# A change to a kernel

A Trainium2 kernel in Tile. Each change is traced through the code before it is run; then its result is given, and at the end why.

## The inputs

From the reference program:

~~~python
D_MODEL = 1024
BATCH = 1
SEQ = 1024
DEPTH = 1
MIX_WIDTH = D_MODEL
HG_HEADS = 4
HG_DK = 128
HG_DV = 128
HG_KEY_WIDTH = HG_HEADS * HG_DK
HG_VAL_WIDTH = HG_HEADS * HG_DV
HG_CHUNK = 64
ATT_HEADS = 8
ATT_KV_HEADS = 2
ATT_GROUP = ATT_HEADS // ATT_KV_HEADS
ATT_HD = 64
ATT_Q_WIDTH = ATT_HEADS * ATT_HD
ATT_KV_WIDTH = ATT_KV_HEADS * ATT_HD
WINDOW = 128
ATT_BLOCK = 128
HG_COLS = 2 * HG_KEY_WIDTH + 2 * HG_VAL_WIDTH
ATT_COLS = ATT_Q_WIDTH + 2 * ATT_KV_WIDTH
IN_COLS = HG_COLS + ATT_COLS
D_FF = 2816
CONV_W = 3
EPS = 1e-6
POOL_WINDOWS = (2, 4, 8, 16)
N_POOL_GROUPS = len(POOL_WINDOWS)
POOL_GROUP_DIM = D_MODEL // 8
POOL_W = N_POOL_GROUPS * POOL_GROUP_DIM
FOX_HEADS = 8
FOX_HEAD_DIM = 64
FOX_W = FOX_HEADS * FOX_HEAD_DIM
Q_BLOCK = 128
OFF_POOL = 0
OFF_Q = OFF_POOL + POOL_W
OFF_K = OFF_Q + FOX_W
OFF_V = OFF_K + FOX_W
OFF_F = OFF_V + FOX_W
OFF_GP = OFF_F + FOX_HEADS
OFF_GF = OFF_GP + D_MODEL
IN_W = OFF_GF + D_MODEL
N_MEM = 256
X_HEADS = 4
def setup_inputs(seed=0):
    out = dict(first_inputs(seed))
    for name, value in second_inputs(seed + 1).items():
        if name != "x":
            out[name + "_2"] = value
    return out
def setup_inputs(seed=0):
    import zlib
    import numpy as np
    out = dict(_drawn_inputs(seed))
    spreads = {}
    factors = {'b_attn': 3.208,
     'hg_norm_w': 4.715,
     'sinks': 8.0,
     'norm_ffn_w': 3.562,
     'conv_b': 4.933,
     'conv_b_2': 8.0}
    for name, (base, spread) in spreads.items():
        noise = np.random.default_rng([zlib.crc32(name.encode()), seed]).standard_normal(out[name].shape)
        drawn = base * np.exp(spread * noise) if base else spread * noise
        out[name] = __import__('jax').numpy.asarray(drawn.astype(out[name].dtype))
    for name, factor in factors.items():
        out[name] = (out[name] * factor).astype(out[name].dtype)
    return out
~~~

## The kernel

This version passes the check below. Parts that the changes do not touch are left out, as marked.

~~~python
from contextlib import ExitStack
import numpy as np
import concourse.bass as bass
import concourse.tile as tile
from concourse import mybir
F32 = mybir.dt.float32
F32R = mybir.dt.float32r
BF16 = mybir.dt.bfloat16
U8 = mybir.dt.uint8
AF = mybir.ActivationFunctionType
ALU = mybir.AluOpType
AX = mybir.AxisListType
# ... lines 13 to 16 left out
DFF = 2816
NFF = DFF // P
# ... lines 19 to 30 left out
def shape_constants():
    ident = np.eye(P, dtype=np.float32)
    q = np.arange(P)[:, None]
    kk = np.arange(2 * P)[None, :]
    dist = q + P - kk
    band = np.where((dist >= 0) & (dist < P), 0.0, NEG).astype(np.float32)
    causal = np.where(np.arange(P)[None, :] <= q, 0.0, NEG).astype(np.float32)
    reset = np.ones((P, 512), np.float32)
    reset[:, ::P] = 0.0
    cnt = np.zeros((P, 4, 16), np.float32)
    for g, w in enumerate((2, 4, 8, 16)):
        cnt[:, g, :] = (1.0 / np.minimum(np.arange(16) + 1, w)).astype(np.float32)
    f = np.concatenate([ident, band, causal, reset, cnt.reshape(P, 64)], axis=1)
    masks = []
    s = np.arange(P)
    for half in LEVELS:
        seg = s // (2 * half)
        first = (s % (2 * half)) < half
        m = np.zeros((P, 64), np.float32)
        for c in range(64):
            m[:, c] = (seg == c // half) & first
        masks.append(m)
    masks.append(np.eye(P, dtype=np.float32))
    return np.ascontiguousarray(f), np.ascontiguousarray(np.concatenate(masks, axis=1))
CF_ID, CF_BAND, CF_CAUS, CF_RST, CF_CNT = 0, 128, 384, 512, 1024
CF_N = 1088
PAIRED = (0, 1, 2, 4, 5, 3, 6, 7)
HEAD, NPAIR, TAIL = 2, 8, 4
GATES = (range(0, 3), range(3, 7), range(7, 10), range(10, 16))
class Build:
    def __init__(self, ctx, tc, A, dbg=None):
        self.tc, self.nc, self.A, self.ctx = tc, tc.nc, A, ctx
        self.dbg = dbg or {}
        self.PE, self.V, self.ACT, self.SP = tc.nc.tensor, tc.nc.vector, tc.nc.scalar, tc.nc.sync
        self.units = []
        self.n_load = self.n_split = self.n_take = 0
        self.raw = {}
        self.hl = {}
        self.n_hl = 5
        self.n_raw = 4
        self.SA = 1
        self.n_any = 0
        self.wd = {}
        self.hid_done = [0, 0]
    def unit(self, shape, src, dest=None, ready=None, pair=False):
        self.units.append(dict(shape=shape, src=src, dest=dest, ready=ready, pair=pair))
    def unit_b(self, ap, c0, pair=False):
        self.unit((8, P), lambda t: [(t, ap[:, c0:c0 + P].rearrange("(k p) c -> p k c", p=P))], pair=pair)
    def unit_a(self, ap, k0, c0, nk=2, nc_=512, dest=None):
        self.unit(
            (nk, nc_),
            lambda t: [(t, ap[k0 * P:(k0 + nk) * P, c0:c0 + nc_].rearrange("(k p) c -> p k c", p=P))],
            dest,
        )
    def pump(self):
        while True:
            self.loads()
            if self.n_split >= min(self.n_load, self.n_take + self.SA):
                return
            u = self.units[self.n_split]
            a, c = u["shape"]
            if u["pair"]:
                return
            if u["dest"] is not None:
                name, i = u["dest"]
                if not hasattr(self, name):
                    return
                hi, lo = getattr(self, name)(i)
            else:
                hi, lo = self.hl_tile(a, c)
            self.split(hi, lo, self.raw.pop(self.n_split))
            self.hl[self.n_split] = (hi, lo)
            self.n_split += 1
    def hl_tile(self, a, c):
        hl = self.hl_p.tile([P, 2, a, c], F32R, tag="hl", name="hl")
        return hl[:, 0], hl[:, 1]
    def split(self, hi, lo, t):
        if len(hi.shape) == 4:
            t = t.rearrange("p (c k) t -> p c k t", c=2)
        self.ACT.copy(hi, t)
        self.V.tensor_tensor(out=lo, in0=t, in1=hi.bitcast(F32), op=ALU.subtract)
    def take_pair(self):
        V = self.V
# ... lines 114 to 124 stand in the diff
        x = self.hl_tile(8, P)
        self.split(*x, r1)
        op.update(S1=part(x, lo4), A22=part(x, hi4))
        s2 = self.nrm.tile([P, 4, P], F32, tag="gbc", name="s2", bufs=2)
        sub(s2, r1[:, hi4], r0[:, lo4])
        op["S2"] = self.hl_tile(4, P)
        self.split(*op["S2"], s2)
        sub(r0[:, hi4], r0[:, hi4], s2)
# ... lines 133 to 142 stand in the diff
            if u["ready"] is not None and not u["ready"]():
                return
            a, c = u["shape"]
            t = self.raw_p.tile([P, a, c], F32, tag="raw", name="raw")
            for dst, src in u["src"](t):
                self.SP.dma_start(out=dst, in_=src)
            self.raw[self.n_load] = t
            self.n_load += 1
    def take(self, n=1, ahead=None):
        self.SA = n
        self.pump()
        assert self.n_split >= self.n_take + n, "unit isn't ready"
        r = [self.hl.pop(self.n_take + i) for i in range(n)]
        self.n_take += n
        self.SA = self.n_hl - n if ahead is None else ahead
        self.pump()
        return r[0] if n == 1 else r
    def mm3(self, ps, lhs, rhs, start, stop):
        self.PE.matmul(ps, lhs[0], rhs[0], start=start, stop=False)
        self.PE.matmul(ps, lhs[0], rhs[1], start=False, stop=False)
        self.PE.matmul(ps, lhs[1], rhs[0], start=False, stop=stop)
    def ps(self, name="mm"):
        return self.psm.tile([P, 512], F32, tag="mm", name=name, bufs=3)
    def ps_any(self):
        self.n_any += 1
        return (self.ps, self.pa, self.ps, self.po, self.ps, self.pa)[self.n_any % 6]()
    def pa(self):
        return self.psx.tile([P, 512], F32, tag="pa", name="pa")
    def po(self):
        return self.psm.tile([P, 512], F32, tag="po", name="po", bufs=1)
    def pt(self):
        return self.psx.tile([P, 512], F32, tag="pt", name="pt")
    def form_b(self, hl, rhs, evac, kts=range(8), halves=(0, 1), col=slice(None)):
        for half in halves:
            ps = self.ps()
            kl = list(kts)
            for i, kt in enumerate(kl):
                self.mm3(ps, (hl[0][:, kt, col], hl[1][:, kt, col]), rhs(kt, half), i == 0, i == len(kl) - 1)
            evac(half, ps)
            yield 650.0 * len(kl)
    def rstd(self, ss, n, scale, w, ss2=None):
        G = self.nc.gpsimd
        t = n.tile([P, 4], F32, tag="rt", name="rt")[:, :w]
        y = n.tile([P, 4], F32, tag="ry", name="ry")[:, :w]
        if ss2 is not None:
            G.tensor_tensor(out=ss, in0=ss, in1=ss2, op=ALU.add)
        G.tensor_scalar(out=t, in0=ss, scalar1=scale, scalar2=EPS, op0=ALU.mult, op1=ALU.add)
        G.tensor_tensor(out=y, in0=t, in1=self.mhalf[:, :w], op=ALU.pow)
        return y
    def gvec(self, name, row=0):
        t = self.nrm.tile([P, D], F32, tag="gbc", name="gbc", bufs=2)
        a = self.A[name]
        a = a if len(a.shape) == 2 else a.rearrange("(o d) -> o d", o=1)
        self.SP.dma_start(out=t, in_=a[row:row + 1, :].to_broadcast([P, D]))
        return t
    def norm_a(self, src):
        junk = self.nrm.tile([P, D], BF16, tag="junk", name="junk", bufs=1)
        ss = self.nrm.tile([P, 4], F32, tag="ss", name="ss")
        self.ACT.activation(junk, src, AF.Square, accum_out=ss[:, 0:1])
        return src, self.rstd(ss[:, 0:1], self.nrm, 1.0 / D, 1)
    def norm_a2(self, pss):
        ss = self.nrm.tile([P, 4], F32, tag="ss", name="ss")
        for n, ps in enumerate(pss):
            junk = self.nrm.tile([P, D], BF16, tag="junk", name="junk", bufs=1)
            self.ACT.activation(junk[:, :512], ps, AF.Square, accum_out=ss[:, n:n + 1])
        return pss, self.rstd(ss[:, 0:1], self.nrm, 1.0 / D, 1, ss[:, 1:2])
    def norm_b(self, n, g, out=None):
        src, inv = n
        if out is None:
            out = self.nrm.tile([P, D], F32, tag="xt", name="xt", bufs=2)
        parts = [(src, slice(0, D))] if not isinstance(src, list) else [(p, slice(512 * i, 512 * i + 512)) for i, p in enumerate(src)]
        for p, sl in parts:
            self.V.scalar_tensor_tensor(out=out[:, sl], in0=p, scalar=inv, in1=g[:, sl], op0=ALU.mult, op1=ALU.mult)
        return out
    def stages(self, fs, g=None, lag=0, sink=None, order=range(NT)):
        vals, wait = {}, []
        act = [None, None]
        def fm():
            tt, n = wait.pop(0)
            if sink:
# ... lines 223 to 227 left out
        def cb(at, first=None):
# ... lines 229 to 232 left out
            for i, f in reversed(list(enumerate(fs))):
                if 0 <= at - i < NT:
                    tt = order[at - i]
                    vals[at - i] = f(tt, vals.get(at - i))
                    if g is not None and i == len(fs) - 1:
                        wait.append((tt, vals[at - i]))
# ... lines 239 to 244 left out
    def to_fm(self, xt, hl, t0, n=P):
        for g in range(2):
            pt = self.pa() if g else self.pt()
# ... lines 248 to 252 left out
            self.ACT.copy(hi, v)
# ... lines 254 to 274 left out
    def form_a(self, hls, lhs, evac, tts=range(NT), nk=2, bank=None):
        n = len(hls) * nk
        for tt in tts:
            ps = (bank or self.ps)()
# ... lines 279 to 282 left out
            yield 650.0 * n
# ... lines 284 to 289 left out
        self.raw_p = ctx.enter_context(tc.tile_pool(name="raw", bufs=self.n_raw))
        self.hl_p = ctx.enter_context(tc.tile_pool(name="hl", bufs=self.n_hl))
# ... lines 292 to 294 left out
        self.psm = ctx.enter_context(tc.tile_pool(name="psm", bufs=4, space=bass.MemoryType.PSUM))
        self.psx = ctx.enter_context(tc.tile_pool(name="psx", bufs=2, space=bass.MemoryType.PSUM))
# ... lines 297 to 308 left out
            self.nrm = self.nrm_es.enter_context(self.tc.tile_pool(name="nrm", bufs=10))
# ... lines 310 to 314 left out
    def merge(self, main, side, ratio):
        m = s = 0.0
        m_on = s_on = True
        while m_on or s_on:
            if m_on and (not s_on or s >= m * ratio):
                try:
                    m += next(main)
                except StopIteration:
                    m_on = False
            else:
                try:
                    s += next(side)
                except StopIteration:
                    s_on = False
    def setup(self):
# ... lines 330 to 357 left out
        self.hid_d = [dr(f"hid{i}_d", [NFF, P, S]) for i in range(2)]
# ... lines 359 to 425 left out
    def plan(self):
# ... lines 427 to 439 left out
        for j in range(4):
            def src(t, j=j):
                r = []
                for kv in range(2):
                    c0 = 2048 + kv * 256 + j * 64
                    r.append((t[:, :, kv * 64:kv * 64 + 64], w_in[:, c0:c0 + 64].rearrange("(k p) c -> p k c", p=P)))
# ... lines 446 to 459 left out
        for n in range(2):
            for k in range(2):
                def src(t, n=n, k=k):
                    r = []
                    for kv in range(2):
                        r0 = 512 + kv * 256 + 2 * k * 64
                        r.append((
# ... lines 467 to 494 left out
            self.unit(
                (8, P),
                lambda t, i=i: [
                    (t[:, 0:4, :], wp[:, i * P:(i + 1) * P].rearrange("(k p) c -> p k c", p=P)),
                    (t[:, 4:8, :], wf[:, i * P:(i + 1) * P].rearrange("(k p) c -> p k c", p=P)),
                ],
            )
        wm = A["w_mix_out_2"][0]
        for n in range(2):
            for k in range(4):
                self.unit_a(wm, 2 * k, 512 * n, dest=("wres", k) if n else None)
        wq = A["w_xq_2"][0]
        for i in range(4):
            self.unit_b(wq, P * i)
        wx = A["w_xo_2"][0]
        for n in range(2):
            for k in range(2):
                self.unit_a(wx, 2 * k, 512 * n)
        self.ffn_units(A["w_up_2"][0], 0, A["w_up_2"][0], DFF, A["w_down_2"][0], 1)
    def ffn_units(self, wg, g0, wu, u0, wd, n):
        for i in range(NFF // 2):
            for w, c0 in ((wg, g0), (wu, u0)):
                for j in range(2):
                    self.unit_b(w, c0 + P * (2 * i + j), pair=True)
        self.wd[n] = wd
        for k0, m, dest in ((0, HEAD, False), (NFF - TAIL, TAIL, True)):
            for i in range(k0, k0 + m):
                self.unit((1, S), lambda t, i=i: [(t[:, 0, :], wd[i * P:(i + 1) * P, :])])
            for i in range(k0, k0 + m):
                self.unit(
                    (1, S), lambda t, i=i: [(t[:, 0, :], self.hid_d[n][i])], dest=("hid_tile", i) if dest else None,
                    ready=lambda i=i: self.hid_done[n] > i,
                )
    def ffn_enter(self, old):
        self.ta_es = ExitStack()
        ta = self.ta_es.enter_context(self.tc.tile_pool(name="ta", bufs=1))
        self.arena = self.act_p.tile([P, 8, S], F32, tag="act", name="arena")
        self.n_arena = 6
        t = ta.tile([P, 3, 4, 2, 4, P], F32R, name="ta")
        self.B = dict(
            B11=t[:, 0], B21=t[:, 1], T1=t[:, 2], T4=old[:, 0:4], B22=old[:, 4:8],
        )
    def ffn_sink(self, tt, xt):
        ACT, V, B = self.ACT, self.V, self.B
        s = tt % 4
        raw = self.arena[:, 0:4, :].rearrange("p a (b k c) -> p (a b) k c", b=2, k=4)
        rb = raw[:, s], raw[:, 4 + s]
        def put(name, v, s=s):
            hi, lo = B[name][:, s, 0], B[name][:, s, 1]
            ACT.copy(hi, v)
            V.tensor_tensor(out=lo, in0=v, in1=hi.bitcast(F32), op=ALU.subtract)
        pts = []
        for g in range(2):
            pt = self.pa() if g else self.pt()
            for k in range(4):
                self.PE.transpose(pt[:, k * P:(k + 1) * P], xt[:, (4 * g + k) * P:(4 * g + k + 1) * P], self.ident)
            v = pt.rearrange("p (k t) -> p k t", k=4)
            pts.append(v)
            if tt < 4:
                put(("B11", "B21")[g], v)
                ACT.copy(rb[g], v)
        if tt >= 4:
            t1 = xt.rearrange("p (a k c) -> p a k c", a=2, k=4)
            t3 = self.arena[:, 4:6, :].rearrange("p a (b k c) -> p (a b) k c", b=2, k=4)
            sub = lambda o, a, b: V.tensor_tensor(out=o, in0=a, in1=b, op=ALU.subtract)
            sub(t1[:, 0], pts[0], rb[0])
            put("T1", t1[:, 0])
            ACT.copy(t1[:, 1], pts[0])
            sub(t3[:, s], pts[1], t1[:, 1])
            put("B22", pts[1])
            V.tensor_tensor(out=rb[0], in0=t3[:, s], in1=rb[0], op=ALU.add)
            sub(rb[1], rb[1], rb[0])
            put("T4", rb[1])
            if tt == NT - 1:
                for name, v in (("T2", raw), ("T3", t3)):
                    B[name] = self.hs_p.tile([P, 4, 2, 4, P], F32R, tag="hs", name=name)
                    for i in range(4):
                        put(name, v[:, i], i)
    def ffn_up(self, n, conv_w, conv_b, fn, conv_u, nff):
        ACT, V, SP = self.ACT, self.V, self.SP
# ... lines 575 to 583 stand in the diff
                    kt == 0, kt == 3,
                )
            return ps
# ... lines 587 to 597 stand in the diff
            add(c21, prod(op["S3"], "T3"), c12)
            add(c12, p5, c12)
            add(c22, p5, c21)
            add(c21, prod(op["A22"], "T4"), c21)
            add(c12, prod(op["S4"], "B22"), c12)
            return z0, z1
        def conv(z, i):
            w = [conv_w[:, w_ * nff + i:w_ * nff + i + 1] for w_ in range(3)]
            c = slot()
            ACT.activation(c, z, AF.Identity, scale=w[2], bias=conv_b[:, i:i + 1])
            for sh in (1, 2):
# ... lines 609 to 619 stand in the diff
                    gs[k] = conv(z[k], i + k)
                    ACT.activation(gs[k], gs[k], fn)
                else:
                    u = conv(z[k], nff // 2 + i + k) if conv_u else z[k]
                    V.tensor_tensor(out=gs[k], in0=u, in1=gs[k], op=ALU.mult)
                    SP.dma_start(out=self.hid_d[n][i + k], in_=gs[k])
                    self.hid_done[n] = i + k + 1
    def ffn_down(self, n, acc, before, cb, res=None):
        ACT, V, SP, wd, hid = self.ACT, self.V, self.SP, self.wd[n], self.hid_d[n]
        self.ta_es.close()
        es = ExitStack()
        up = es.enter_context(self.tc.tile_pool(name="ua", bufs=1))
        ua = up.tile([P, 4, 6, 512], F32, name="ua")
        ub = [self.act_p.tile([P, 16, 512], F32, tag="act", name="ub") for _ in range(2)]
        pl = [t[:, 6 * i:6 * i + 6, :] for t in ub for i in range(2)] + [ua[:, i] for i in range(4)]
        tmp = ub[0][:, 12:16, :]
        h0, h1 = slice(0, 512), slice(512, 1024)
        def rows(ap, kt, nk=1):
            return ap[kt * P:(kt + nk) * P]
        def load(k, j):
            t, kb = pl[j], HEAD + 2 * j
            if k == 0:
                SP.dma_start(out=t[:, 0:2, :], in_=rows(wd, kb, 2)[:, h1].rearrange("(k p) c -> p k c", p=P))
                SP.dma_start(out=t[:, 3:5, :].rearrange("p a c -> p (a c)"), in_=hid[kb + 1])
            elif k == 1:
                SP.dma_start(out=t[:, 2, :], in_=rows(wd, kb + 1)[:, h0])
                SP.dma_start(out=t[:, 5, :], in_=hid[kb][:, h1])
            else:
                SP.dma_start(out=t[:, 2, :], in_=rows(wd, kb)[:, h0])
                SP.dma_start(out=t[:, 3, :], in_=hid[kb][:, h0])
        def sub(t, o, a, b, op=ALU.subtract):
            V.tensor_tensor(out=t[:, o, :], in0=t[:, a, :], in1=t[:, b, :], op=op)
        def operands(i, t):
            if i == 0:
                sub(t, 1, 1, 0, ALU.add)
                sub(t, 4, 4, 3)
            elif i == 2:
                sub(t, 1, 1, 2)
                sub(t, 4, 5, 4)
            elif i == 3:
                sub(t, 2, 0, 1)
                sub(t, 3, 4, 3)
            elif i == 5:
                sub(t, 4, 3, 4)
            elif i == 6:
                sub(t, 1, 2, 1)
            p, q = ((1, 4), (2, 3), (1, 4), (2, 3), (2, 3), (0, 4), (1, 5))[i]
            hl = self.hl_tile(2, 512)
            self.split(*hl, t[:, p:q + 1:q - p, :])
            return hl
        add = lambda o, a, b: V.tensor_tensor(out=o, in0=a, in1=b, op=ALU.add)
        def evac(i, s, ps):
            c11, c21 = acc(s)[:, h0], acc(s)[:, h1]
            c12, c22 = acc(4 + s)[:, h0], acc(4 + s)[:, h1]
            t = tmp[:, s]
            if i == 0:
                add(c12, ps, c12)
                add(c22, ps, c22)
            elif i == 1:
                ACT.copy(t, ps)
                add(c11, ps, c11)
            elif i == 2:
                add(t, ps, t)
                add(c12, t, c12)
            elif i == 3:
                add(t, ps, t)
                add(c21, t, c21)
                add(c22, t, c22)
            else:
                c = (c11, c21, c12)[i - 4]
                add(c, ps, c)
        def plain(nk, hd, w, evac, cb):
            for tt in range(NT):
                for nn in range(2):
                    ps = self.ps_any()
                    for k in range(nk):
                        lhs = tuple(x[:, 0, tt * P:(tt + 1) * P] for x in hd[k])
                        r = tuple(x[:, 0, nn * 512:(nn + 1) * 512] for x in w[k])
                        self.mm3(ps, lhs, r, k == 0, k == nk - 1)
                    evac(acc(tt)[:, nn * 512:(nn + 1) * 512], ps)
# ... lines 700 to 704 left out
        plain(HEAD, u[HEAD:], u[:HEAD], ACT.copy, lambda tt: None)
        if res is not None:
            for tt in range(NT):
                x = self.nrm.tile([P, D], F32, tag="xt", name="x", bufs=2)
                SP.dma_start(out=x, in_=rows(res, tt))
                V.tensor_tensor(out=acc(tt), in0=acc(tt), in1=x, op=ALU.add)
        for i in range(7):
            banks = [f() for f in ((self.ps, self.ps, self.ps, self.po) if i % 2 == 0 else (self.pa, self.pa, self.pt, self.pt))]
# ... lines 713 to 731 left out
    def block1(self):
# ... lines 733 to 783 left out
        def ev_v(tt, ps):
            t = ev.tile([P, 512], F32, tag="ev", name="ev")
            ACT.copy(t, ps)
# ... lines 787 to 795 left out
        def att():
            yield from self.form_a(self.take(4), lhs, ev_gate)
            for j in range(4):
# ... lines 799 to 803 left out
                yield from self.form_b(hl, rhs, evq)
            ba = self.v["b_attn"]
            def evk(half, ps):
                sl = slice(half * 512, half * 512 + 512)
                for a in range(2):
# ... lines 809 to 812 left out
                    ACT.copy(ak[a][o, sl], hi.bitcast(F32))
            yield from self.form_b(self.take(), rhs, evk)
            def evv(half, ps):
# ... lines 816 to 820 left out
                ACT.copy(av[:, half * 4:half * 4 + 4, :], pt.rearrange("p (i d) -> p i d", i=4))
            yield from self.form_b(self.take(), rhs, evv)
        vals = self.form_a(self.take(4), lhs, ev_v)
        next(vals)
        next(vals)
        def main():
            yield from vals
            yield from att()
# ... lines 829 to 841 left out
        def wout(t, cb=None):
# ... lines 843 to 846 left out
            for at, tt in enumerate(PAIRED if cb else range(NT)):
                for n in range(2):
# ... lines 849 to 851 left out
                    yield from self.form_a(hls_[2 * n:2 * n + 2], lhs_, evw, tts=(tt,))
# ... lines 853 to 864 left out
        self.ffn_up(0, self.v["conv_w"], self.v["conv_b"], AF.Silu, False, NFF)
# ... lines 866 to 870 left out
    def hgrn(self, hg, kg, bg, S_st, scT):
        ACT, V, SP, PE = self.ACT, self.V, self.SP, self.PE
        H = range(4)
        st = {}
        def load(c):
# ... lines 876 to 881 left out
            st[c] = dict(q=q, v=v, k=kg[:, :, sl], b=bg[:, :, sl])
        def prep_state(c):
            d = st[c]
# ... lines 885 to 896 left out
        def prep_level(c, l):
            d = st[c]
# ... lines 899 to 911 left out
        def scores(c, l):
            d = st[c]
            half = LEVELS[l]
            ns = 64 // half
            x = d.pop(("x", l))
            pa = self.pa()
            if half >= 32:
                for i in range(ns):
                    r = slice(i * 2 * half, i * 2 * half + half)
                    t = slice(r.stop, r.stop + half)
                    for h in H:
                        PE.matmul(pa[r, h * half:(h + 1) * half], x[:, h, r], x[:, h, t], start=True, stop=True)
                    ACT.copy(scT[r, :, t], pa[r, :4 * half].rearrange("p (h t) -> p h t", h=4))
                return
            for h in H:
                t = x[:, h, :].rearrange("p (s w r) -> p s w r", s=ns, w=2)[:, :, 1, :]
                for i in range(2):
                    r = slice(64 * i, 64 * i + 64)
                    PE.matmul(pa[r, h * 32:h * 32 + 32], x[:, h, r], t[:, ns // 2 * i:ns // 2 * (i + 1), :], start=True, stop=True)
            for i in range(2):
# ... lines 932 to 934 left out
                V.copy_predicated(out=o, mask=m, data=pa[r, :128].rearrange("p (h s r) -> p h s r", h=4, s=ns // 2))
        def diag(c):
            d = st[c]
            pa = self.pa()
            for i in range(2):
                r = slice(64 * i, 64 * i + 64)
                for h in H:
                    PE.matmul(pa[r, h * 64:h * 64 + 64], d["k"][:, h, r], d["q"][:, h, r], start=True, stop=True)
            for i in range(2):
                r = slice(64 * i, 64 * i + 64)
                V.copy_predicated(
                    out=scT[r, :, r], mask=self.dmask[r, None, r].to_broadcast([64, 4, 64]),
                    data=pa[r, :256].rearrange("p (h t) -> p h t", h=4),
                )
        def keys_tm(c):
            d = st[c]
# ... lines 951 to 954 left out
            ACT.copy(t, pt.rearrange("p (h t) -> p h t", h=4))
            d["kT"] = t
        def state(c):
            d = st[c]
            pa = self.pa()
            for h in H:
                PE.matmul(pa[:, h * P:(h + 1) * P], d["kT"][:, h, :], d["v"][:, h, :], start=True, stop=True)
            new, old = S_st[:, (c + 1) % 2], S_st[:, c % 2]
            if c == 0:
                V.tensor_copy(new, pa.rearrange("p (h t) -> p h t", h=4))
            else:
                for h in H:
                    V.scalar_tensor_tensor(out=new[:, h, :], in0=old[:, h, :], scalar=d["dec"][:, h, :], in1=pa[:, h * P:(h + 1) * P], op0=ALU.mult, op1=ALU.add)
        def outputs(c):
            d = st[c]
            pa = self.po()
            for h in H:
                o = pa[:, h * P:(h + 1) * P]
# ... lines 973 to 976 left out
            ACT.copy(o, pa.rearrange("p (h d) -> p h d", h=4))
            d["o"] = o
        def finish(c):
            d = st[c]
# ... lines 981 to 990 left out
        def finish2(c):
            d = st[c]
# ... lines 993 to 995 left out
        def store(c, direct=None):
            d = st.pop(c)
# ... lines 998 to 1001 left out
            if direct is not None:
                hi, lo = direct[:, 0], direct[:, 1]
                ACT.copy(hi, v)
                V.tensor_tensor(out=lo, in0=v, in1=hi.bitcast(F32), op=ALU.subtract)
                return
            t = hg.tile([P, 4, P], F32, tag="of", name="of", bufs=1)
            ACT.copy(t, v)
# ... lines 1009 to 1012 left out
        yield 0.0
        prep_level(0, 1)
        yield 0.0
        for c in range(NT):
            if c + 1 < NT:
                load(c + 1)
            for l in range(7):
# ... lines 1020 to 1025 left out
                elif l in (1, 4) and "r" in st.get(e, ()):
                    finish2(e)
                elif l in (2, 5) and "r" in st.get(e, ()):
# ... lines 1029 to 1032 left out
                yield 880.0
# ... lines 1034 to 1037 left out
            yield 1300.0
# ... lines 1039 to 1042 left out
            yield 2600.0
        for e in range(ended[0], NT):
            while e not in self.gates_done:
                yield 100.0
# ... lines 1047 to 1051 left out
    def swa(self, sw, ak, av, mix):
        ACT, V, SP, PE = self.ACT, self.V, self.SP, self.PE
        st = {}
        def load(n):
# ... lines 1056 to 1058 left out
            for a in range(2):
                r, o = slice(64 * a, 64 * a + 64), slice(64 - 64 * a, 128 - 64 * a)
                q = sw.tile([P, 4, P], F32R, tag=f"qs{a}", name="qs")
                ACT.copy(q[r], t[r])
                V.tensor_tensor(out=q[o], in0=t[r], in1=q[r].bitcast(F32), op=ALU.subtract)
                qs.append(q)
            return qs
        def scores(n, kv):
            if kv == 0:
                st["q", n] = load(n)
            q = st["q", n][kv]
# ... lines 1070 to 1075 left out
            for jj in range(2):
                pa = self.pa()
                for j2 in range(2):
                    j = jj * 2 + j2
                    o = pa[:, j2 * 256:j2 * 256 + nk]
                    PE.matmul(o, q[:, j, :], ak[kv][:, k0:k0 + nk], start=True, stop=False)
                    PE.matmul(o, q[r, j, :], ak[2][r, k0:k0 + nk], start=False, stop=True)
                for j2 in range(2):
                    j = jj * 2 + j2
                    V.tensor_tensor_reduce(
                        out=p[:, j, :nk], in0=pa[:, j2 * 256:j2 * 256 + nk], in1=self.band[:, 2 * P - nk:], scale=1.0,
# ... lines 1087 to 1098 left out
            st["p", n, kv] = (p, nk)
        def turn(n, kv):
            p, nk = st.pop(("p", n, kv))
            ts = []
            for kb_ in range(nk // P):
# ... lines 1104 to 1107 left out
                if kb_ == 0:
                    ACT.copy(t, pt)
                else:
                    V.tensor_copy(t, pt)
                ts.append(t)
            st["t", n, kv] = ts
        def pv(n):
            ts = [st.pop(("t", n, kv)) for kv in range(2)]
            pa = self.po()
            k0 = max(0, n - 1)
            nb = len(ts[0])
            for i in range(nb):
                for kv in range(2):
                    r = slice(kv * 64, kv * 64 + 64)
                    PE.matmul(pa[r, :], av[:, k0 + i, r], ts[kv][i], start=i == 0, stop=i == nb - 1)
            o = pa.rearrange("p (j t) -> p j t", j=4)
            hi, lo = mix[:, n, 0], mix[:, n, 1]
            ACT.copy(hi, o)
# ... lines 1126 to 1128 left out
        for i in range(N + 3):
            if i < N:
                scores(*steps[i])
                yield 900.0
            if 1 <= i <= N:
                turn(*steps[i - 1])
                yield 900.0
            if i >= 3 and i % 2 == 1:
                pv((i - 3) // 2)
                yield 2000.0
    def end1(self):
# ... lines 1140 to 1142 left out
        def before():
# ... lines 1144 to 1146 left out
                m = self.nrm.tile([P, D], F32, tag="xt", name="mem", bufs=2)
# ... lines 1148 to 1153 left out
            g1.append(self.gvec("final_norm_w"))
            g2.append(self.gvec("mix_pre_g_2"))
# ... lines 1156 to 1162 left out
        def cb(tt):
            if not cbs:
                c, self.flush2, self.act2 = self.stages([lambda tt, _: self.norm_a(self.h(tt)), s1], g2[0], 0)
                cbs.append(c)
            cbs[0](tt)
        return before, cb
    def block2(self):
# ... lines 1170 to 1196 left out
        def pool_mix(g):
            for half in range(2):
                sl = slice(half * 512, half * 512 + 512)
                ps = self.pa()
# ... lines 1201 to 1204 left out
        for g in range(4):
            ua[g] = p1.tile([P, S], F32, tag="u", name="u")
            def evu(half, ps, g=g):
                ACT.copy(ua[g][:, half * 512:half * 512 + 512], ps)
# ... lines 1209 to 1237 left out
        def evv(tt, ps):
            v = ps.rearrange("p (h d) -> p h d", h=8)
            hi, lo = vs[:, tt, :, 0:64], vs[:, tt, :, 64:128]
            ACT.copy(hi, v)
# ... lines 1242 to 1244 left out
        slots = [0]
# ... lines 1246 to 1249 left out
        def pair(i):
# ... lines 1251 to 1260 left out
            def evk(half, ps):
                sl = slice(half * 512, half * 512 + 512)
                for a in range(2):
                    hi = ks[a][R[a], sl]
                    ACT.copy(hi, ps[R[a]])
                    V.tensor_tensor(out=kl[R[a], sl], in0=ps[R[a]], in1=hi.bitcast(F32), op=ALU.subtract)
                    ACT.copy(ks[a][R[1 - a], sl], ps[R[a]])
            yield from self.form_b(self.take(), rhs, evq)
            yield from self.form_b(self.take(), rhs, evk)
            st_qk[i] = qs, ks, kl
        st_qk = {}
        def gates(js):
            for i in js:
                def evg(half, ps, i=i):
                    t = fx.tile([P, 512], F32, tag="ge", name="ge")
                    ACT.copy(t, ps)
                    ACT.dma_start(out=self.gates_d[i][:, half * 512:half * 512 + 512], in_=t)
                yield from self.form_b(self.take(), rhs, evg)
        self.drain(pair(0))
        for i in range(4):
            def main(i=i):
                yield from gates(GATES[i])
                if i < 3:
                    yield from pair(i + 1)
            self.merge(main(), self.fox(fx, st_qk.pop(i), vs, i), 0.55)
# ... lines 1286 to 1299 left out
        for n in range(16 + LAG):
            i, half = n // 2, n % 2
            if n < 16:
# ... lines 1303 to 1307 left out
                for j in range(2):
# ... lines 1309 to 1311 left out
                    gg.append(t)
# ... lines 1313 to 1317 left out
            if n >= LAG:
                n -= LAG
                i, half = n // 2, n % 2
                def evf(half, ps, g=gs.pop(n), i=i):
# ... lines 1322 to 1324 left out
                    ACT.copy(hi, g[0])
# ... lines 1326 to 1346 left out
        self.ffn_up(1, self.v["conv_w_2"], self.v["conv_b_2"], AF.Gelu_apprx_tanh, True, 2 * NFF)
# ... lines 1348 to 1357 left out
        self.ffn_down(1, acc, lambda: gp.append(self.gvec("ffn_post_g_2")), cb)
        flush()
    def out_a(self, lhs, hls, nk, cb, order=range(NT)):
        n = len(hls) // 2
        for at, tt in enumerate(order):
            pss = []
            for i in range(2):
                bank = self.po if (2 * at + i) % 4 == 3 else self.ps
                self.drain(self.form_a(hls[i * n:(i + 1) * n], lhs, lambda tt, ps: pss.append(ps), tts=(tt,), nk=nk, bank=bank))
# ... lines 1367 to 1381 left out
    def kv_mem(self, p1):
        ACT = self.ACT
        mh = self.memh
        for i in range(4):
# ... lines 1386 to 1390 left out
            ACT.copy(t[:, :256], ps[:, :256])
            ACT.dma_start(out=self.km_d[i], in_=t[:, :256])
        hls = self.take(4)
        def ev(tt, ps):
            t = p1.tile([P, 512], F32, tag="kve", name="kve")
            ACT.copy(t, ps)
# ... lines 1397 to 1399 left out
    def fox(self, fx, qk, vs, i):
        ACT, V, SP, PE = self.ACT, self.V, self.SP, self.PE
        qs, ks, kl = qk
        st = {}
        def scores(hh, qb):
            if qb == 0:
                t = fx.tile([P, S], F32, tag="nc", name="nc", bufs=1)
                SP.dma_start(out=t, in_=self.nc_d[2 * i + hh:2 * i + hh + 1, :].to_broadcast([P, S]))
                st["nc", hh] = t
            ncb = st["nc", hh]
# ... lines 1410 to 1414 left out
            for b in range((nk + 511) // 512):
# ... lines 1416 to 1418 left out
                pa = self.pa()
                PE.matmul(pa[:, :n], qs[hh][:, qsl], ks[hh][:, sl], start=True, stop=False)
                PE.matmul(pa[:, :n], qs[hh][r, qsl], kl[r, sl], start=False, stop=not diag)
                if diag:
                    PE.matmul(pa[:, n - P:n], self.identb, self.causb, start=False, stop=True)
                V.tensor_tensor_reduce(
                    out=p[:, sl], in0=pa[:, :n], in1=ncb[:, sl], scale=1.0,
# ... lines 1426 to 1432 left out
            st["p", hh, qb] = p
        def out(hh, g):
            ps = [st.pop(("p", hh, 2 * g + j)) for j in range(2)]
            po = self.po()
            nb = 2 * g + 2
            for c in range(g + 1):
# ... lines 1439 to 1441 left out
                for kb in (2 * c, 2 * c + 1):
                    js = (0, 1) if kb < nb - 1 else (1,)
                    cols.append((kb, w, js[0] * P))
# ... lines 1445 to 1448 left out
                ACT.copy(t[:, 0, :w], pt[:, :w])
                V.tensor_tensor(out=t[:, 1, :w], in0=pt[:, :w], in1=t[:, 0, :w].bitcast(F32), op=ALU.subtract)
                for kb, w0, o0 in cols:
                    n = 2 * P - o0
                    for a in range(2):
                        PE.matmul(
                            po[:, o0:2 * P], vs[:, kb, 2 * i + hh, :], t[:, a, w0:w0 + n],
                            start=kb == 0 and a == 0, stop=kb == nb - 1 and a == 1,
                        )
                yield 110.0 * (w // P) + 440.0
            r = slice(hh * 64, hh * 64 + 64)
            og = fx.tile([P, 2, 2 * P], F32, tag="og", name="og", bufs=1)
            ACT.copy(og[r, 0], po[64:128, :2 * P])
            V.tensor_tensor(out=og[r, 1], in0=po[0:64, :2 * P], in1=og[r, 0], op=ALU.add)
            SP.dma_start(out=self.br_d[4 + i][r, g * 2 * P:(g + 1) * 2 * P], in_=og[r, 1])
        steps = [(hh, g) for hh in range(2) for g in range(4)]
        for n in range(len(steps) + 1):
            if n < len(steps):
                hh, g = steps[n]
                for j in range(2):
                    scores(hh, 2 * g + j)
                    yield 110.0 * (2 * g + j + 1)
            if n:
                yield from out(*steps[n - 1])
    def cross(self, xa, act):
# ... lines 1474 to 1480 left out
        st = {}
        def scores(h, half):
            p = xa.tile([P, 4, 256], F32, tag="p", name="p")
            m = xa.tile([P, 2, 4], F32, tag="m", name="m")
            for a in range(2):
                pa = self.pa()
                for b in range(2):
                    t0 = half * 512 + (2 * a + b) * P
                    PE.matmul(pa[:, b * 256:b * 256 + 256], q[:, h, t0:t0 + P], km[:, h, :], start=True, stop=True)
                V.tensor_reduce(out=m[:, 0, 2 * a:2 * a + 2], in_=pa.rearrange("p (b k) -> p b k", b=2), op=ALU.max, axis=AX.X, negate=True)
                for b in range(2):
                    j = 2 * a + b
                    ACT.activation(p[:, j, :], pa[:, b * 256:b * 256 + 256], AF.Exp, bias=m[:, 0, j:j + 1], accum_out=m[:, 1, j:j + 1])
            st["p", h, half] = p, m
        def turn(h, half):
            p, m = st.pop(("p", h, half))
# ... lines 1497 to 1500 left out
            for b in range(2):
# ... lines 1502 to 1506 left out
                else:
                    ACT.copy(t[:, b, :], pt)
            st["t", h, half] = t
        def pv(h, half):
            t = st.pop(("t", h, half))
            if "o" not in st:
                st["o"] = self.tiled()
            po = self.po()
            for b in range(2):
                PE.matmul(po, vm[:, b, h * P:(h + 1) * P], t[:, b, :], start=b == 0, stop=b == 1)
            hi, lo = (st["o"][:, 4 * half:4 * half + 4, a, h, :] for a in range(2))
            po = po.rearrange("p (s t) -> p s t", s=4)
            ACT.copy(hi, po)
            V.tensor_tensor(out=lo, in0=po, in1=hi.bitcast(F32), op=ALU.subtract)
# ... lines 1521 to 1534 left out
        return st["o"]
# ... lines 1536 to 1553 left out
~~~

## The check

Each version is built for the chip and then run in the instruction-level simulator with its race detector on. The run must end, and the outputs must be finite and agree with the reference within bounds. A version can fail by a data race, a semaphore race, a deadlock, NaN or inf, wrong values, a read of memory that it has not written, or a refusal by the build. The simulator fills memory that was never written with NaN and refuses most reads of bytes that still belong to an earlier tile. Tile gives a tile its slot at its first write; tiles of one tag take their slots in the order in which the code first writes them, while other ready work may be reordered; a deadlock over slots is found when the kernel is built.

## Change 1, to the kernel above

~~~diff
--- before.py
+++ after.py
@@ -114,11 +114,14 @@
         self.loads()
         assert self.n_split == self.n_take and self.n_load >= self.n_take + 2 and self.units[self.n_take]["pair"]
         r0, r1 = (self.raw.pop(self.n_take + i) for i in range(2))
+        self.n_take += 2
+        self.n_split += 2
         lo4, hi4 = slice(0, 4), slice(4, 8)
         part = lambda hl, sl: (hl[0][:, sl, :], hl[1][:, sl, :])
         x = self.hl_tile(8, P)
         self.split(*x, r0)
         op = dict(A11=part(x, lo4), A12=part(x, hi4))
+        yield op
         sub = lambda o, a, b: V.tensor_tensor(out=o, in0=a, in1=b, op=ALU.subtract)
         sub(r0[:, lo4], r0[:, lo4], r1[:, lo4])
         V.tensor_tensor(out=r1[:, lo4], in0=r1[:, lo4], in1=r1[:, hi4], op=ALU.add)
@@ -133,10 +136,8 @@
         x = self.hl_tile(8, P)
         self.split(*x, r0)
         op.update(S3=part(x, lo4), S4=part(x, hi4))
-        self.n_take += 2
-        self.n_split += 2
         self.loads()
-        return op
+        yield
     def loads(self):
         while self.n_load < min(len(self.units), self.n_split + self.n_raw):
             u = self.units[self.n_load]
@@ -575,9 +576,9 @@
         def slot():
             self.n_arena += 1
             return self.arena[:, (self.n_arena - 1) % 8, :]
-        def prod(op, b):
+        def prod(op, b, bank=None):
             b = self.B[b]
-            ps = self.ps_any()
+            ps = (bank or self.ps_any)()
             for kt in range(4):
                 self.mm3(
                     ps, (op[0][:, kt, :], op[1][:, kt, :]), (b[:, :, 0, kt, :], b[:, :, 1, kt, :]),
@@ -587,11 +588,15 @@
         def add(o, ps, z):
             V.tensor_tensor(out=o, in0=ps, in1=z, op=ALU.add)
         h0, h1 = slice(0, 512), slice(512, 1024)
-        def products(op):
+        def begin(bank=(None, None)):
+            g = self.take_pair()
+            op = next(g)
             z0, z1 = slot(), slot()
+            ACT.copy(z0[:, h0], prod(op["A11"], "B11", bank[0]))
+            return g, op, prod(op["A12"], "B21", bank[1]), z0, z1
+        def products(st):
+            g, op, p2, z0, z1 = st
             c11, c12, c21, c22 = z0[:, h0], z0[:, h1], z1[:, h0], z1[:, h1]
-            ACT.copy(c11, prod(op["A11"], "B11"))
-            p2 = prod(op["A12"], "B21")
             p5 = prod(op["S1"], "T1")
             add(c12, prod(op["S2"], "T2"), c11)
             add(c11, p2, c11)
@@ -609,11 +614,16 @@
                 V.scalar_tensor_tensor(out=c[:, sh:], in0=z[:, :S - sh], scalar=w[2 - sh], in1=c[:, sh:], op0=ALU.mult, op1=ALU.add)
             return c
         gs = {}
-        op = self.take_pair()
+        q = [begin((self.ps, self.ps)), begin((self.ps, self.po))]
+        next(q[0][0])
         for j in range(NFF):
-            z = products(op)
-            if j + 1 < NFF:
-                op = self.take_pair()
+            st = q.pop(0)
+            z = products(st)
+            if q:
+                next(q[0][0])
+            elif j + 1 < NFF:
+                q.append(begin())
+                next(q[0][0])
             i = j // 2 * 2
             for k in range(2):
                 if j % 2 == 0:
~~~

### Trace

**Step 1. Hunks in order.**
- `take_pair`, first hunk: it becomes a generator. `n_take` and `n_split` advance by 2 before the first split, and `yield op` follows the A11/A12 tile (tag "hl").
- `take_pair`, second hunk: the old increments go and `return op` becomes a bare `yield`. The S1/A22, S2 and S3/S4 tiles now follow the first yield, and so do the later accesses of `r0` and `r1` (tag "raw").
- `prod`: takes an optional bank function, else `ps_any`.
- `begin`/`products`: A11 and A12 move into `begin`, which also draws arena rows z0 and z1. The A12 bank `p2` stays live until `products`.
- Main loop: two pairs are begun up front, with banks (ps, ps) and (ps, po). Later pairs begin one at a time.

**Step 2. Unit counters.** Let t be `n_take` at entry. The first `begin` calls `loads()`, which stops at t+4; units t and t+1 are popped and both counters become t+2. The second `begin` calls `loads()` up to t+6, pops t+2 and t+3, and both counters become t+4. The assertion holds each time: `n_split == n_take`, and `n_load` is at least two ahead. For j = 0 the queue holds pair 1, so `next` runs its rest. For j = 1 to 20 the queue is empty and `begin()` supplies pair j+1. At j = 21 neither branch runs. That makes 22 pairs, or NFF, and each generator is advanced exactly twice, so no StopIteration arises.

**Step 3. Raw slots.** The pool has `n_raw = 4`. The loads of t+4 and t+5 are traced while pair 0's `r0` and `r1` still have readers ahead. Can this block? Those DMAs wait for slots, but pair 0's rest needs only units t and t+1, "gbc" and hl tiles. None of these depends on the waiting DMAs, and ready work may pass them. The same holds for t+6 and t+7 against pair 1. This closes.

**Step 4. hl slots.** `n_hl` is set to 5 in the printed constructor. First-write order is P0a, P1a, P0b, P0c, P0d, which is exactly five tiles. P0a and P1a are read only by the A11 and A12 products in `begin`, so they free early and P1b (S1/A22) and P1c (S2) can take them. P1d needs one more from pair 0's products. Steady state has four new tiles after the previous products. The hl pool alone makes no cycle.

**Step 5. Arena rows.** Number the rows relative to the first draw.
- Without `conv_u`: z(0)=0,1; z(1)=2,3; gs of j=0 is 4,5; z(2)=6,7 in j=1; z(3)=0,1 in j=2; gs of j=2 is 2,3; z(4)=4,5 in j=3. z(1) was last read in j=1, before gs took 2,3, and the store of rows 4,5 was traced before z(4).
- With `conv_u`: z(1)=2,3, gs=4,5, z(2)=6,7, u=0,1 in j=1; then z(3)=2,3, gs=4,5, z(4)=6,7, u=0,1.

No live row is redrawn, through the last trip. Tracked accesses order the reuse.

**Step 6. Values.** c11 is written in `begin` and read by `add(c12, prod(op["S2"], "T2"), c11)` before `add(c11, p2, c11)`. That is the old arithmetic. `op` is the same dict that `op.update` fills on the second `next`, so S1, S2, S3, S4 and A22 exist before `products`. Each new product reads SBUF operands and writes a 512-column fp32 bank, which is legal.

**Step 7. PSUM held at the start.** "mm" has 3 bufs, "po" 1, and "pa" and "pt" 2 each from `psx`. Pair 0: A11 in mm is freed by its copy; p2_0 stays in mm. Pair 1: A11 in mm is freed; p2_1 stays in the only "po" slot. Its only reader is `add(c11, p2, c11)` in `products(1)`. Does `products(0)` want "po" meanwhile? Its five products call `ps_any`, which rotates (ps, pa, ps, po, ps, pa) and reaches "po" in most phases.

**Step 8. Phase.** The printed callers of `ps_any` are `prod` and `plain`. Nothing printed calls it before block 1's `ffn_up`, so `n_any` is 0 there on the printed lines; left-out lines could shift it. The draws are:
- `products(0)`: p5=pa, S2=ps, S3=po, A22=ps, S4=pa.
- `products(1)`: p5=ps, S2=pa, then the rest.

**Step 9. Follow the wait.** S3_0 cannot write "po" until p2_1 is released.
- p2_1 is released after `add(c11, p2, c11)` of pair 1. That write must follow the read of the same c11 by the add that consumes S2_1's product.
- S2_1 takes the third "pa" tile. The two before it are p5_0 and S4_0.
- p5_0 is read by `add(c12, p5, c12)` and `add(c22, p5, c21)`. The first overwrites c12, which `add(c21, prod(op["S3"], "T3"), c12)` reads; the second reads the c21 that add writes. Both wait for S3_0.
- S4_0 is freed only by the final `add(c12, ...)`, which follows the p5 add on c12.

So both "pa" slots wait for S3_0, S3_0 waits for p2_1, and p2_1 waits for a "pa" slot. Reordering cannot help, because S4_0 precedes S2_1 in the tag's first-write order. This is a closed cycle.

**Step 10. Other phases, in case a left-out line moves `n_any`.**
- n mod 6 = 1: S2_0 is on "po". p2_0, p5_0 and S3_0 fill the three mm slots, so S4_0 and then S2_1 are stuck. This is a cycle too.
- n mod 6 = 2: S2_1 itself draws "po", held by p2_1, which waits for S2_1. This is again a cycle.
- n mod 6 = 3, 4 or 5: "po" falls on p5_1, S4_0 or A22_0. S2_1 can then still get a bank and the start resolves.

The second `ffn_up` comes after 22·7 − 4 = 150 draws, which is 0 mod 6, plus 16 for each `plain`. It meets the same hazard at another phase. One printed `plain` adds 4 mod 6; any second one is in left-out lines.

**Step 11. Collisions.** Could this be a bank conflict instead? The Trainium skill's PSUM page says that two engines in one bank and quadrant at once raise an error. Here every bank is a separate tile whose slot passes on only after release, so the failure is waiting, not overlap.

**Step 12. Weighing.** Counters, arena, raw and hl slots hold. The riskiest new element is p2_1 parked in the single "po" slot across `products(0)`, which rotates into "po". At the phase that the printed lines give, the cycle is certain on every schedule and should be found when the kernel is built. The remaining doubt is an unseen `ps_any` call that shifts the phase in both FFNs. The forecast is a deadlock over slots.

Verdict before the run: it deadlocks (chance of passing: 10 in 100).

### Result

The version deadlocked.

~~~text
DeadlockException: Deadlock detected!
Tile ub_7651 (needed by I-7673, InstDMACopy from kernel.py::652) is waiting for a slot of tag 'act' of pool 'act' (bufs=2); all of that tag's slots are held by arena_4383, tiled_3282.
Tile x_7839 (needed by I-7840, InstDMACopy from kernel.py::719) is waiting for a slot of tag 'xt' of pool 'nrm' (bufs=2); all of that tag's slots are held by x_7833, x_7836.
Tile po_4982 (needed by I-4983, InstMatmult from kernel.py::162) is waiting for a slot of tag 'po' (without tag= or offset=, a tile's tag is its name) of pool 'psm' (bufs=1); all of that tag's slots are held by po_4923.
Tile raw_5164 (needed by I-5165, InstDMACopy from kernel.py::149) is waiting for a slot of tag 'raw' (without tag= or offset=, a tile's tag is its name) of pool 'raw' (bufs=4); all of that tag's slots are held by raw_4902, raw_4904, raw_4950, raw_4952.
Tile hl_5152 (needed by I-5153, InstTensorCopy from kernel.py::110) is waiting for a slot of tag 'hl' (without tag= or offset=, a tile's tag is its name) of pool 'hl' (bufs=5); all of that tag's slots are held by hl_4947, hl_5028, hl_5033, hl_5037, hl_5120.
Tile pa_5061 (needed by I-5062, InstMatmult from kernel.py::162) is waiting for a slot of tag 'pa' (without tag= or offset=, a tile's tag is its name) of pool 'psx' (bufs=2); all of that tag's slots are held by pa_4954, pa_5012.
Tile mm_5106 (needed by I-5107, InstMatmult from kernel.py::162) is waiting for a slot of tag 'mm' (without tag= or offset=, a tile's tag is its name) of pool 'psm' (bufs=3); all of that tag's slots are held by mm_4998, mm_5048, mm_5076.
If the tiles on a line above must be live at the same time, raise bufs= for their tag or give some of them another tag.
  line 1560, in kernel: with tile.TileContext(nc) as tc, ExitStack() as ctx:
~~~

## Trying a fix

Steps 7 to 9 found this cycle: `po_4923` is p2_1, `po_4982` is S3_0, `pa_4954` and `pa_5012` are p5_0 and S4_0, and `pa_5061` is S2_1. The repair must free p2's bank inside `begin`; z1's first half lies idle until S3.

~~~diff
--- before.py
+++ after.py
@@ -594,5 +594,6 @@
             z0, z1 = slot(), slot()
             ACT.copy(z0[:, h0], prod(op["A11"], "B11", bank[0]))
-            return g, op, prod(op["A12"], "B21", bank[1]), z0, z1
+            ACT.copy(z1[:, h0], prod(op["A12"], "B21", bank[1]))
+            return g, op, z1[:, h0], z0, z1
         def products(st):
             g, op, p2, z0, z1 = st
~~~

The copy releases "po" before `products(0)` needs it, at any phase of `ps_any`; only p5 then stays across two draws. `add(c11, p2, c11)` reads the copied fp32 values before `add(c21, prod(op["S3"], "T3"), c12)` overwrites them. Writing z1 earlier brings a risk, but by the draw order its row has no later-traced reader of old data. The five "hl" slots still suffice. What remains is a fault that the deadlock hid. Chance of passing: 87 in 100.

The patched version passed the check.

The run confirms that the build no longer deadlocks and that the results agree with the reference; the patched version was not run on a chip. The patch cures the fault at the price of one ScalarE copy per pair, and both early starts stay. "The repair must free p2's bank inside `begin`" is too strong: keeping pair 0's products and pair 1's S2 product off `po` is another place to mend. The second FFN's phase stays unproven.

## Why change 1 failed

The deciding rule comes from the code and the message: `po` has `bufs=1`, and a slot passes on only after its last reader. The changed `begin` parks a product there whose reader stands in its own pair's `products` call, after all of pair 0's products. Before the change p2 was drawn inside its own `products`, with only the S1 and S2 products of the same pair between it and its one reader.

On a chip. The build stops while the instructions are being ordered, so no program exists and nothing reaches a chip.

The trace in hindsight. The forecast was right, and step 9 decided it. Steps 8 and 10 lean on left-out lines for `n_any`; the tags in the message fit a start of 0 mod 6 in the first FFN.

On the second, step 10 says more than the printed lines settle: 150 draws is 0 mod 6, and one `plain` adds 16, giving phase 4. "It meets the same hazard at another phase" would not hold there, since step 10 itself says that phase 4 resolves. Two `plain` calls would give phase 2, a cycle. That count rests on left-out lines, and the failed build does not show it. The patched version parks no p2 in a bank, so its pass does not tell the phases apart.

To carry over. When a change keeps a PSUM tile live across another work item's products, list every tag those products draw, the rotating bank picker at its actual phase included. Then check that the parked tile's reader does not depend, through values or through slots of any tag, on a product that waits for the parked slot.
